# A change to a kernel

A Trainium2 kernel in Tile. Each change is traced through the code before it is run; then its result is given, and at the end why.

## The inputs

From the reference program:

~~~python
D_MODEL = 4096
BATCH = 1
SEQ = 256
DEPTH = 2
N_EVEN = (DEPTH + 1) // 2
N_ODD = DEPTH // 2
EPS = 1e-6
ROPE_THETA = 500000.0
HEAD_DIM = 128
ROT_DIM = HEAD_DIM // 4
S5_WIDTH = D_MODEL // 4
S5_GROUP = 16
S5_GROUPS = S5_WIDTH // S5_GROUP
S5_STATE = 64
DIL_PATTERNS = ((128, 1), (512, 4), (2048, 16))
N_DIL = len(DIL_PATTERNS)
DIL_HEADS = D_MODEL // 512
DIL_WIDTH = DIL_HEADS * HEAD_DIM
EVEN_IN = 2 * S5_WIDTH + 3 * N_DIL * DIL_WIDTH + DIL_WIDTH
EVEN_MIX = S5_WIDTH + DIL_WIDTH
MLA_HEADS = D_MODEL // HEAD_DIM
MLA_NOPE = HEAD_DIM - ROT_DIM
MLA_V = HEAD_DIM
Q_RANK = 1536
KV_RANK = 512
IDX_HEADS = D_MODEL // 128
IDX_DIM = 128
IDX_TOPK_MAX = 256
Q_BLOCK = 128
C_WIDTH = MLA_HEADS * MLA_V
ODD_IN = Q_RANK + KV_RANK + ROT_DIM + IDX_DIM + IDX_HEADS + C_WIDTH
kernel_name = 'hybrid_s5_dilated_dsa_trunk'
~~~

The reference program's inputs, by name, type and shape:

~~~text
x: float32 [1, 256, 4096]
even_norm: float32 [1, 4096]
even_w_in: float32 [1, 4096, 12288]
s5_lambda_re: float32 [1, 64, 64]
s5_lambda_im: float32 [1, 64, 64]
s5_log_step: float32 [1, 64]
s5_b_re: float32 [1, 64, 64, 16]
s5_b_im: float32 [1, 64, 64, 16]
s5_c_re: float32 [1, 64, 16, 64]
s5_c_im: float32 [1, 64, 16, 64]
s5_d: float32 [1, 1024]
s5_glu_w: float32 [1, 1024, 1024]
s5_glu_b: float32 [1, 1024]
even_w_out: float32 [1, 2048, 4096]
odd_norm: float32 [1, 4096]
odd_w_in: float32 [1, 4096, 6336]
mla_q_norm: float32 [1, 1536]
mla_kv_norm: float32 [1, 512]
idx_k_norm: float32 [1, 128]
mla_w_uq: float32 [1, 1536, 4096]
mla_w_uk: float32 [1, 512, 32, 96]
mla_w_uv: float32 [1, 512, 32, 128]
idx_w_q: float32 [1, 1536, 4096]
odd_w_out: float32 [1, 4096, 4096]
final_norm: float32 [4096]
~~~

## The kernel

This version passes the check below. Parts that the changes do not touch are left out, as marked.

~~~python
import math
import numpy as np
import concourse.bass as bass
import concourse.tile as tile
from concourse import mybir
F32 = mybir.dt.float32
F32R = mybir.dt.float32r
I32 = mybir.dt.int32
AF = mybir.ActivationFunctionType
OP = mybir.AluOpType
D = 4096
L = 256
EPS = 1e-6
# ... lines 14 to 16 left out
NPAIR = 32
# ... lines 18 to 39 left out
_f = [('ge', 32), ('go', 32), ('gq', 12), ('gkv', 4), ('lre', 32), ('lim', 32), ('lst', 32),
      ('sd', 8), ('nv', 32), ('rope', 128), ('ropi', 192)]
SP = {}
# ... lines 43 to 46 left out
SPW = _o
def _blocks(n):
    k = -(-n // 512)
    out, o = [], 0
    for i in range(k):
        w = min(-(-n // (k * 16)) * 16, n - o)
        out.append((o, w))
        o += w
    return out
def head_cols(h):
    c = []
    for g in range(3):
        for j in range(2):
            b = 2 * S5W + g * 3 * 1024 + j * 1024 + h * HD
            c.append(np.arange(b, b + HD))
    for g in range(3):
        b = 2 * S5W + g * 3 * 1024 + 2 * 1024 + h * HD
        c.append(np.arange(b, b + HD))
    b = 2 * S5W + 9 * 1024 + h * HD
    c.append(np.arange(b, b + HD))
    return np.concatenate(c)
def column_plan():
# ... lines 69 to 81 left out
    for g in range(8):
# ... lines 83 to 85 left out
        uq.append(np.concatenate(c))
# ... lines 87 to 92 left out
def pack_weight(w, chunks, kper, korder=None):
    kt = w.shape[0] // 128
    korder = korder or list(range(kt))
    w3 = w.reshape(kt, 128, w.shape[1])
    out = []
    for cols in chunks:
        for s in range(0, kt, kper):
            blk = w3[korder[s:s + kper]][:, :, cols]
            out.append(blk.transpose(1, 0, 2).reshape(-1))
    return np.concatenate(out)
def lay_out(inp):
# ... lines 104 to 106 left out
    a['xtok'] = np.ascontiguousarray(x)
    a['xT'] = np.ascontiguousarray(x.T.reshape(8, 4, 128, L).transpose(0, 2, 1, 3).reshape(8, 128, 4 * L))
# ... lines 109 to 116 left out
    a['w_uk'] = pack_weight(f['mla_w_uk'][0].reshape(KVR, -1), plan['uk'], 2)
    a['w_uv'] = pack_weight(f['mla_w_uv'][0].reshape(KVR, -1), plan['uv'], 2)
    a['w_odd_out'] = np.concatenate([pack_weight(f['odd_w_out'][0], plan['odd_out'][:3], 1),
                                     pack_weight(f['odd_w_out'][0], plan['odd_out'][3:], 2)])
    sp = np.zeros((128, SPW), np.float32)
    def put(n, v):
        sp[:, SP[n][0]:SP[n][1]] = v
    put('ge', f['even_norm'][0].reshape(32, 128).T)
    put('go', f['odd_norm'][0].reshape(32, 128).T)
    put('gq', f['mla_q_norm'][0].reshape(12, 128).T)
    put('gkv', f['mla_kv_norm'][0].reshape(4, 128).T)
    def pairs(v):
        return v.reshape(NPAIR, 128).T
# ... lines 130 to 132 left out
    put('sd', f['s5_d'][0].reshape(8, 128).T)
# ... lines 134 to 137 left out
    rope = np.concatenate([c, c, -s, s], 1).reshape(2, 128, 64).transpose(1, 0, 2).reshape(128, 128)
    put('rope', rope)
    r2 = rope.reshape(128, 2, 64)
    put('ropi', np.concatenate([np.concatenate([r2[64:, 0]] * 2), r2[:, 1], r2[:, 1]], 1))
    a['sp'] = sp
    i = np.arange(128)[:, None]
    j = np.arange(128)[None, :]
    mk = np.zeros((128, 3, 256), np.float32)
    for g, dil in enumerate((1, 4, 16)):
        same = (i - j) % dil == 0
# ... lines 148 to 151 left out
        mk[:, g, :128] = np.where(off & same, 0.0, NEG)
        mk[:, g, 128:] = np.where((j <= i) & same, 0.0, NEG)
    a['mk'] = mk.reshape(128, 768)
    a['ident'] = np.eye(128, dtype=np.float32)
    def blockdiag(re, im):
        o = np.zeros((128, NPAIR, 2, 32), np.float32)
        for r, v in enumerate((re, im)):
            v4 = v.reshape(NPAIR, 2, 64, 16)
            for half in range(2):
                o[half * 64:(half + 1) * 64, :, r, half * 16:(half + 1) * 16] = v4[:, half].transpose(1, 0, 2)
# ... lines 162 to 168 stand in the diff
    return {k: np.ascontiguousarray(v) for k, v in a.items()}
SHAPES = {
# ... lines 171 to 177 stand in the diff
    def __init__(self, name, w, off, ks, kper, ncols, act, evac, req=None, begin=None):
        self.name, self.w, self.off, self.ks, self.kper, self.ncols = name, w, off, ks, kper, ncols
# ... lines 180 to 183 left out
class Side:
    def __init__(self):
        self.jobs = []
    def add(self, gen, rate=1.0, first=False):
        j = [gen, rate, 0.0, False]
        self.jobs.insert(0, j) if first else self.jobs.append(j)
        return j
# ... lines 191 to 198 left out
    def advance(self):
        for j in list(self.jobs):
            j[2] += j[1]
            while j[2] >= 1.0 and not j[3]:
                j[2] -= 1.0
                self.step(j)
    def finish(self, j):
        while not j[3]:
# ... lines 207 to 210 left out
def _build(nc, tc, t, debug):
    from contextlib import ExitStack
    ctx = ExitStack()
    with ctx:
        cp = ctx.enter_context(tc.tile_pool(name="const", bufs=1))
        big = ctx.enter_context(tc.tile_pool(name="big", bufs=1))
        st = ctx.enter_context(tc.tile_pool(name="stream", bufs=1))
# ... lines 218 to 220 left out
        V, A, G, T, DMA = nc.vector, nc.scalar, nc.gpsimd, nc.tensor, nc.sync
        banks = [ps.tile([128, 512], F32, name=f"bank{i}") for i in range(8)]
        x2d = dr.tile([L, D], F32, name="x2d") if debug is None or 'x2' not in debug else debug['x2']
        gated = dr.tile([128, 2, D], F32, name="gated") if debug is None or 'gate' not in debug else debug['gate']
# ... lines 225 to 231 left out
        sp = cp.tile([128, SPW], F32, name="sp")
        ident = cp.tile([128, 128], F32, name="ident")
# ... lines 234 to 237 left out
        def spc(n, i=None):
            a, b = SP[n]
            return sp[:, a:b] if i is None else sp[:, a + i:a + i + 1]
        rope = spc('rope').rearrange("p (t c) -> p t c", t=2)
        steps = []
        side = Side()
        def add_chunk(c):
            n = len(c.ks) // c.kper
# ... lines 246 to 257 stand in the diff
                cs = slice(k * wd // parts, (k + 1) * wd // parts)
                DMA.dma_start(r[:, cs], src[:, cs])
            raw[i] = r
        def split(i, parts=1):
            c = steps[i][0]
            wd = c.kper * c.ncols
            r = raw.pop(i)
            if c.defer and steps[i][1] >= len(c.ks) // c.kper - c.defer:
                h = u['f'].tile([128, wd], F32R, name="dh", bufs=c.defer)
                l = u['f'].tile([128, wd], F32R, name="dl", bufs=c.defer)
            else:
                h = st.tile([128, wd], F32R, name="wh", tag="wh", bufs=3)
# ... lines 270 to 277 stand in the diff
                nb = len(c.blocks)
                c.banks = [[banks[main_set[(rot['main'] + q * nb + b) % len(main_set)]] for b in range(nb)]
                           for q in range(2)]
                rot['main'] += 2 * nb
            hls = hl.pop(i)
            n = len(c.ks) // c.kper
            if c.half:
                half_products(c, s, hls)
                return
            if not c.defer or s < n - c.defer:
                for q in range(2):
                    products(c, s, q, hls)
                return
            c.kept = getattr(c, 'kept', []) + [(s, hls)]
            products(c, s, 0, hls)
            if last:
                c.mid(c)
                for s, hls in c.kept:
                    products(c, s, 1, hls)
# ... lines 297 to 304 left out
        def products(c, s, q, hls):
            h, l = hls
            tok = slice(q * 128, (q + 1) * 128)
            n = len(c.ks) // c.kper
            for kk in range(c.kper):
                xh, xl = c.act(c.ks[s * c.kper + kk])
                f0 = s == 0 and kk == 0
                l0 = s == n - 1 and kk == c.kper - 1
                b0 = kk * c.ncols
                for b, (o, n_) in enumerate(c.blocks):
                    acc = c.banks[q][b][:, :n_]
                    T.matmul(acc, xh[:, tok], h[:, b0 + o:b0 + o + n_], start=f0, stop=False)
                    T.matmul(acc, xh[:, tok], l[:, b0 + o:b0 + o + n_], start=False, stop=False)
                for b, (o, n_) in enumerate(c.blocks):
                    acc = c.banks[q][b][:, :n_]
                    T.matmul(acc, xl[:, tok], h[:, b0 + o:b0 + o + n_], start=False, stop=l0)
        def split_to(hi, lo, src, scale=None):
            split_all([(hi, lo, src, scale)])
        def split_all(parts):
            for hi, lo, src, scale in parts:
                if scale is None:
                    A.activation(hi, src, AF.Copy)
                else:
                    A.activation(hi, src, AF.Copy, scale=scale)
            for hi, lo, src, scale in parts:
                if scale is None:
                    V.tensor_tensor(lo, src, hi.bitcast(F32), op=OP.subtract)
                else:
                    V.scalar_tensor_tensor(lo, src, scale, hi.bitcast(F32), op0=OP.mult, op1=OP.subtract)
# ... lines 334 to 348 left out
        def rstd_of(y, sums, n):
            v = tmp2[:, 0, :]
            total(v, sums)
            G.tensor_scalar(v, v, 1.0 / n, EPS, op0=OP.mult, op1=OP.add)
            rsqrt(y, v)
        def factor_of(f, sums, n):
# ... lines 355 to 359 left out
            G.tensor_scalar(v, v, EPS, None, op0=OP.add)
# ... lines 361 to 368 left out
        def scaled(d, src, scale, k):
            if k == 0:
                if scale is None:
                    A.activation(d, src, AF.Copy)
                else:
                    A.activation(d, src, AF.Copy, scale=scale)
            elif scale is None:
                V.tensor_copy(d, src)
            else:
                V.tensor_scalar(d, src, scale, None, op0=OP.mult)
# ... lines 379 to 383 left out
        def rope_tabs(n):
            c = rope[:, :, None, 0:32].to_broadcast([128, 2, n, 32])
            s = rope[:, :, None, 32:64].to_broadcast([128, 2, n, 32])
            return c, s
        ep = ctx.enter_context(ExitStack())
        e = ep.enter_context(tc.tile_pool(name="even", bufs=1))
        xh = big.tile([128, 32, L], F32R, name="xh", tag="xh")
        xl = big.tile([128, 32, L], F32R, name="xl", tag="xl")
# ... lines 392 to 405 stand in the diff
                kt = 4 * i + k
                split_to(xh[:, kt, :], xl[:, kt, :], p[:, k * L:(k + 1) * L], spc('ge', kt))
        def sums_gen():
            xt = t['xtok'].rearrange("(t p) c -> p t c", p=128)
            for _ in range(7):
                yield
            for i in range(4):
                g = e.tile([128, 2, 1024], F32, name="xs", tag="A")
                DMA.dma_start(g, xt[:, :, i * 1024:(i + 1) * 1024])
# ... lines 415 to 419 left out
            rstd_of(rstd, ss[:, :, 0:4], D)
            yield
        s5 = {}
        def tiny(name):
            return e.tile([128, NPAIR], F32, name=name)
        def pexp(out, x, a, b, ki, c):
# ... lines 426 to 441 left out
            yield
            V.tensor_copy(ki, b)
# ... lines 444 to 454 stand in the diff
                w[n] = e.tile([128, 2, 4, 32], F32, name="t_" + n, tag=n)
            na, nb = w['m1'][:, 0], w['m1'][:, 1]
            kk, z = w['m2'][:, 0], w['m2'][:, 1]
            s, c = w['sc'][:, 0], w['sc'][:, 1]
            p8 = slice(b4 * 4, b4 * 4 + 4)
            nv = spc('nv')[:, None, :].to_broadcast([128, 4, 32])
            V.tensor_tensor(na, nv, s5['ta'][:, p8, None].to_broadcast([128, 4, 32]), op=OP.mult)
            V.tensor_tensor(nb, nv, s5['tb'][:, p8, None].to_broadcast([128, 4, 32]), op=OP.mult)
# ... lines 463 to 483 left out
            s5['ab', b4] = ab
            yield
            q8 = e.tile([128, 6, 4], F32, name="q8")
            mag, lr, li = s5['mag'][:, p8], s5['lr'][:, p8], spc('lim')[:, p8]
# ... lines 488 to 501 left out
            V.tensor_tensor(ci, ci, tt, op=OP.subtract)
            V.tensor_tensor(ci, ci, den, op=OP.mult)
            yield
            bp = bps.pop(b4)
            if b4 + 1 < 8:
                bp_dma(b4 + 1)
            bb = e.tile([128, 2, 4, 32], F32, name="bb")
            tm = w['n2'][:, 0]
            crb = cr[:, :, None].to_broadcast([128, 4, 32])
            cib = ci[:, :, None].to_broadcast([128, 4, 32])
            G.tensor_tensor(bb[:, 0], bp[:, :, 0], crb, op=OP.mult)
            G.tensor_tensor(tm, bp[:, :, 1], cib, op=OP.mult)
            G.tensor_tensor(bb[:, 0], bb[:, 0], tm, op=OP.subtract)
            G.tensor_tensor(bb[:, 1], bp[:, :, 1], crb, op=OP.mult)
            G.tensor_tensor(tm, bp[:, :, 0], cib, op=OP.mult)
# ... lines 517 to 519 left out
            s5['bb', b4] = bb
        def s5_operands(b4):
            bb = s5.pop(('bb', b4))
            bk = side_bank()
            for r in range(2):
# ... lines 525 to 538 stand in the diff
            tab = e.tile([128, 2, 16, 16], F32, name="tab", bufs=2)
            n2 = e.tile([128, 2, 16, 16], F32, name="n2", tag="n2")
            a2 = ab[:, :, q, 16:32]
            bc = ab[:, 0, q, 0:16]
            bs = ab[:, 1, q, 0:16]
            G.tensor_tensor(tab, a2[:, :, :, None].to_broadcast([128, 2, 16, 16]),
                            bc[:, None, None, :].to_broadcast([128, 2, 16, 16]), op=OP.mult)
            for r in range(2):
                G.tensor_tensor(n2[:, r], a2[:, 1 - r, :, None].to_broadcast([128, 16, 16]),
                                bs[:, None, :].to_broadcast([128, 16, 16]), op=OP.mult)
            G.tensor_tensor(tab[:, 0], tab[:, 0], n2[:, 0], op=OP.subtract)
            G.tensor_tensor(tab[:, 1], tab[:, 1], n2[:, 1], op=OP.add)
            s5['tab', p] = tab.rearrange("p r a b -> p r (a b)")
        def s5_prep():
            for _ in range(5):
# ... lines 554 to 556 left out
            w5 = e.tile([128, 4, NPAIR], F32, name="w5", tag="sc")
            dt, a, b, cc = (w5[:, k] for k in range(4))
            ki = e.tile([128, NPAIR], I32, name="s5ki", tag="n2")
            s5.update(lr=lr, mag=mag, ta=ta, tb=tb)
            yield from pexp(dt, spc('lst'), a, b, ki, cc)
            G.tensor_scalar(lr, spc('lre'), -1e-4, None, op0=OP.min)
            G.tensor_tensor(ta, lr, dt, op=OP.mult)
            yield from pexp(mag, ta, a, b, ki, cc)
            G.tensor_tensor(ta, spc('lim'), dt, op=OP.mult)
# ... lines 566 to 572 left out
            G.tensor_tensor(tb, ta, a, op=OP.subtract)
# ... lines 574 to 577 left out
        def s5_main(stage):
            for i in range(4):
                bk = side_bank()
                for k in range(2):
                    ct = 2 * i + k
                    for q in range(2):
                        T.transpose(bk[:, k * L + q * 128:k * L + (q + 1) * 128],
                                    stage[:, q, ct * 128:(ct + 1) * 128], ident)
# ... lines 586 to 592 stand in the diff
            for b4 in range(8):
# ... lines 594 to 600 stand in the diff
                        s5_angle_table(p + 1)
                    tab = s5.pop(('tab', p))
                    bk = side_bank()
                    bu = bk.rearrange("p (r c) -> p r c", r=2)
                    for r in range(2):
                        T.matmul(bu[:, r], stk[0:96, 0, j, r * 128:(r + 1) * 128], stk[0:96, 1, j, :], start=True, stop=True)
                    m1 = e.tile([128, 2, L], F32, name="m1", tag="m1")
                    m2 = e.tile([128, 2, L], F32, name="m2", tag="m2")
                    sc = e.tile([128, 2, L], F32, name="sc", tag="sc")
# ... lines 610 to 615 stand in the diff
                    yield
# ... lines 617 to 629 stand in the diff
                else:
                    yield
                bk = side_bank()
# ... lines 633 to 648 stand in the diff
            cur['yl'] = big.tile([128, 8, L], F32R, name="yl", tag="mla")
            for k in range(0, 8, 2):
                split_to(cur['yh'][:, k:k + 2, :], cur['yl'][:, k:k + 2, :], yT[:, k:k + 2, :], 0.5)
                yield
        def even_head(h, stage):
            zs = stage[:, :, 1152:1280]
            mx = e.tile([128, 2, 3], F32, name="mx")
            sm = e.tile([128, 4, 2], F32, name="sm")
            v6 = stage[:, :, 0:768].rearrange("p t (n c) -> p t n c", n=6)[:, :, :, 0:32]
            c6, s6 = rope_tabs(6)
            for q in range(2):
                rr = e.tile([128, 2, 6, 32], F32, name="rr", tag="n2")
                rope_to(G, v6[:, q], rr[:, 0], rr[:, 1], c6[:, q], s6[:, q])
                if q == 0:
# ... lines 663 to 668 stand in the diff
            S = e.tile([128, 3, 384], F32, name="S", tag="SP", bufs=2)
            qk = {}
            def tr(g):
                bk = side_bank()
                for a in range(2):
                    for q in range(2):
                        T.transpose(bk[:, a * L + q * 128:a * L + (q + 1) * 128],
                                    stage[:, q, (2 * g + a) * 128:(2 * g + a + 1) * 128], ident)
                o = e.tile([128, 2, L], F32, name="qkT", bufs=2)
                A.activation(o, bk.rearrange("p (a c) -> p a c", a=2), AF.Copy)
                qk[g] = o
            def score(g):
# ... lines 681 to 684 left out
                V.tensor_tensor_reduce(S[:, g, 0:128], bk[:, 0:128], mk[:, g, 128:256], 1.0, NEG,
                                       OP.add, OP.max, mx[:, 0, g:g + 1])
                V.tensor_tensor_reduce(S[:, g, 128:384], bk[:, 128:384], mk[:, g, :], 1.0, NEG,
# ... lines 688 to 697 left out
            V.tensor_scalar(sm[:, 0], sm[:, 0], -SCALE, None, op0=OP.mult)
            A.activation(S[:, :, 0:128], S[:, :, 0:128], AF.Exp, bias=sm[:, 0, 0:1], scale=SCALE,
# ... lines 700 to 705 stand in the diff
            yield
            PT = e.tile([128, 3, 384], F32, name="PT", tag="SP", bufs=2)
            for g in range(3):
                bk = side_bank()
                for a in range(3):
                    T.transpose(bk[:, a * 128:(a + 1) * 128], S[:, g, a * 128:(a + 1) * 128], ident)
                A.activation(PT[:, g, :], bk[:, :384], AF.Copy)
                yield
            bk = side_bank()
            for g in range(3):
                T.matmul(bk[:, 0:128], PT[:, g, 0:128], stage[:, 0, 768 + g * 128:896 + g * 128],
                         start=(g == 0), stop=(g == 2))
            for g in range(3):
                for a in range(2):
                    T.matmul(bk[:, 128:256], PT[:, g, 128 + a * 128:256 + a * 128],
                             stage[:, a, 768 + g * 128:896 + g * 128],
# ... lines 722 to 728 left out
            for q in range(2):
                T.transpose(bk[:, q * 128:(q + 1) * 128], ob[:, q], ident)
            split_to(mhb[:, h, :], mlb[:, h, :], bk[:, :L])
            yield
        cur = {}
        def act_x(k):
            return xh[:, k, :], xl[:, k, :]
        woff = 0
        def req_u(k):
            while cur['xdone'] < k // 4:
                side.step(cur['x'])
        def x_gen():
            cur['xdone'] = 0
# ... lines 742 to 768 stand in the diff
            def f(c):
                u0 = 8 * i
# ... lines 771 to 781 left out
                for h in range(NH_E):
                    if u0 <= 10 * h + 9 < u0 + 8:
                        half = ring[:, :, 10 * (h % 2):10 * (h % 2) + 10, :].rearrange("p t n c -> p t (n c)")
                        cur['head', h] = side.add(even_head(h, half), 0.56, first=True)
            return f
        for i in range(10):
            add_chunk(Chunk(f'h{i}', 'w_even_in', woff, list(range(32)), 1, 1024, act_x, evac_heads(i)))
            woff += D * 1024
        def evac_z(c):
            side.finish(cur['head', NH_E - 1])
            side.finish(s5['job'])
# ... lines 793 to 805 left out
        def begin_glu():
            gb = e.tile([128, 1024], F32, name="gb", tag="SP", bufs=2)
            DMA.dma_start(gb, t['glub'].to_broadcast([128, 1024]))
            cur['gb'] = gb
        def evac_glu(c):
# ... lines 811 to 813 left out
            for q in range(2):
                for b in range(2):
                    src = c.banks[q][b]
                    tg = ('tab', 'tab', 'm1', 'm2')[2 * q + b]
                    th = e.tile([128, 512], F32, name="gt", tag=tg, bufs=2 if tg == 'tab' else 1)
                    V.tensor_tensor(th, src, gb[:, b * 512:(b + 1) * 512], op=OP.add)
                    A.activation(th, th, AF.Tanh, scale=0.5)
                    ths.append((th, z[:, q, b * 512:(b + 1) * 512]))
            mha = big.tile([128, 8, L], F32R, name="mha", tag="mha")
            mla = big.tile([128, 8, L], F32R, name="mla", tag="mla")
            cur['mha'], cur['mla'] = mha, mla
            cur['adone'] = 0
            def aout():
# ... lines 827 to 831 left out
                for i in range(4):
                    bk = side_bank()
                    for k in range(2):
                        ct = 2 * i + k
                        for q in range(2):
                            T.transpose(bk[:, k * L + q * 128:k * L + (q + 1) * 128],
                                        z[:, q, ct * 128:(ct + 1) * 128], ident)
# ... lines 839 to 841 left out
                    split_to(mha[:, 2 * i:2 * i + 2, :], mla[:, 2 * i:2 * i + 2, :], tm)
# ... lines 843 to 848 left out
        def act_mix(k):
            if k < 8:
                return cur['mha'][:, k, :], cur['mla'][:, k, :]
            return mhb[:, k - 8, :], mlb[:, k - 8, :]
        def req_mix(k):
            if k < 8:
                while cur['adone'] <= k or (k == 7 and not cur['aj'][3]):
                    side.step(cur['aj'])
        xres = {}
        def req_eo(i):
            def f(k):
                req_mix(k)
                if k == (7 if i == 0 else 9):
                    r = e.tile([128, 2, 1024], F32, name="x2s", tag="AB"[i % 2])
                    DMA.dma_start(r, t['xtok'].rearrange("(t p) c -> p t c", p=128)[:, :, i * 1024:(i + 1) * 1024])
                    xres[i] = r
            return f
        def evac_eo(i):
            def f(c):
                if i >= 2:
                    side.finish(cur['x2j', i - 2])
                if i == 0:
                    cur['x2h'] = big.tile([128, 32, L], F32R, name="x2h", tag="xh")
                    cur['x2l'] = big.tile([128, 32, L], F32R, name="x2l", tag="xl")
# ... lines 873 to 879 left out
                def g():
                    for q in range(2):
                        sq = e.tile([128, 1024], F32, name="sq", tag="SP", bufs=2)
                        A.activation(sq, r[:, q], AF.Square, accum_out=ss[:, q, i:i + 1])
                    yield
                    for u in range(4):
                        bk = side_bank()
                        for k in range(2):
                            ct = 2 * u + k
                            for q in range(2):
                                T.transpose(bk[:, k * L + q * 128:k * L + (q + 1) * 128],
                                            r[:, q, ct * 128:(ct + 1) * 128], ident)
# ... lines 892 to 904 left out
        od = {}
# ... lines 906 to 938 left out
        def evac_a1(c):
# ... lines 940 to 942 left out
            od['mk'] = o.tile([128, 128], F32, name="cmask")
# ... lines 944 to 946 left out
            stage = o.tile([128, 2, 1024], F32, name="a1", tag="A", bufs=2)
            evac_scaled(c, lambda q: stage[:, q], None)
            def g():
                for q in range(2):
                    sq = o.tile([128, 1024], F32, name="sq")
# ... lines 952 to 955 left out
        def evac_a2(c):
            o = od['p']
            stage = o.tile([128, 2, 1024], F32, name="a2", tag="A", bufs=2)
            evac_scaled(c, lambda q: stage[:, q], None)
            def g():
                for q in range(2):
                    sq = o.tile([128, 1024], F32, name="sq")
                    for k in range(2):
                        cs = slice(512 * k, 512 * k + 512)
                        A.activation(sq[:, cs], stage[:, q, cs], AF.Square, accum_out=ss[:, q, 1 + k:2 + k])
# ... lines 966 to 969 left out
                yield from cq_split(stage, 0, 4, 8, norm_col)
                for q in range(2):
                    V.tensor_scalar(stage[:, q, 512:1024], stage[:, q, 512:1024], fkv[:, q:q + 1], None, op0=OP.mult)
                yield
                yield from cq_split(stage, 512, 4, 12, norm_col)
            od['j2'] = side.add(g(), 0.5)
        def evac_a3(c):
            o = od['p']
            stage = o.tile([128, 2, 192], F32, name="a3")
            evac_scaled(c, lambda q: stage[:, q], None)
# ... lines 980 to 983 left out
            def g():
                for q in range(2):
                    sq = o.tile([128, 1024], F32, name="sq")
                    A.activation(sq[:, 0:HD], stage[:, q, c_ki:c_wi], AF.Square, accum_out=ss[:, q, 4:5])
# ... lines 988 to 991 left out
                for q in range(2):
                    V.tensor_scalar(krope[:, q], stage[:, q, c_kr:c_ki], rstd[:, q:q + 1], None, op0=OP.mult)
                    V.scalar_tensor_tensor(kn[:, q], stage[:, q, c_ki:c_wi], fki[:, q:q + 1], od['gki'],
                                           op0=OP.mult, op1=OP.mult)
                    V.tensor_scalar(wi[:, q], stage[:, q, c_wi:c_wi + NH], rstd[:, q:q + 1],
# ... lines 997 to 1004 left out
                for q in range(2):
                    T.transpose(bk[:, q * 128:(q + 1) * 128], kn[:, q], ident)
                A.activation(kiT, bk[:, :L], AF.Copy)
# ... lines 1008 to 1012 left out
                A.activation(od['wi0'][0:64], wi[64:128, 0, 0:16], AF.Copy)
                A.activation(od['wi0'][64:128], wi[64:128, 0, 16:32], AF.Copy)
                yield
                od['cqp'] = o.tile([128, 12, 128], F32R, name="cqp")
                for k, tl in enumerate('hl'):
                    cs = slice(64 * k, 64 * k + 64)
                    G.tensor_copy(od['cqp'][:, 0:8, cs], od['ca_' + tl][:, :, 64:128])
                    G.tensor_copy(od['cqp'][:, 8:12, cs], od['cb_' + tl][:, 0:4, 64:128])
# ... lines 1021 to 1023 left out
        add_chunk(Chunk('a2', 'w_odd_in', D * 1024, list(range(32)), 1, 1024, act_x2, evac_a2))
        add_chunk(Chunk('a3', 'w_odd_in', 2 * D * 1024, list(range(32)), 4, 192, act_x2, evac_a3))
        off = D * (2048 + 192)
# ... lines 1027 to 1046 left out
        def gate_chunk(i):
            add_chunk(Chunk(f'g{i}', 'w_odd_in', goff + i * D * 1024, list(range(32)), 1, 1024, act_x2, evac_gate(i)))
        gate_chunk(0)
        def idx_all():
            o = od['p']
            qt = {}
            def tr(p):
                stage = od['iq', p // 4]
                j = p % 4
                bk = side_bank()
                for k, u0 in enumerate((j, 4 + j, 8 + j)):
                    T.transpose(bk[:, k * 128:(k + 1) * 128], stage[:, u0 * 128:(u0 + 1) * 128], ident)
                qt[p] = o.tile([128, 384], F32, name="iqT", bufs=2)
                A.activation(qt[p], bk[:, :384], AF.Copy)
            def score(p):
                q = qt.pop(p)
                rl = o.tile([128, 640], F32, name="irl", bufs=2)
                bk = side_bank()
                T.matmul(bk[:, 0:128], q[:, 0:128], od['kiT'][:, 0:128], start=True, stop=True)
                T.matmul(bk[:, 128:384], q[:, 128:256], od['kiT'], start=True, stop=True)
                A.activation(rl[:, 0:384], bk[:, :384], AF.Relu)
                bk = side_bank()
                T.matmul(bk[:, 0:256], q[:, 256:384], od['kiT'], start=True, stop=True)
                A.activation(rl[:, 384:640], bk[:, :256], AF.Relu)
                for k, (d, s0, s1, w) in enumerate(((od['acc0'], 0, 128, od['wi0'][:, p:p + 1]),
                                                    (od['acc'][:, 128:384], 128, 384, od['wi'][:, 1, p:p + 1]),
                                                    (od['acc'][:, 128:384], 384, 640, od['wi'][:, 1, 16 + p:17 + p]))):
                    if p == 0 and k < 2:
                        V.tensor_scalar(d, rl[:, s0:s1], w, None, op0=OP.mult)
                    else:
                        V.scalar_tensor_tensor(d, rl[:, s0:s1], w, d, op0=OP.mult, op1=OP.add)
            for p in range(NH // 2 + 1):
                if p < NH // 2:
# ... lines 1080 to 1086 stand in the diff
                    yield
                if p > 0:
                    score(p - 1)
                    yield
        def begin_iq(i):
            def f():
                if i == 0:
                    o = od['p']
                    side.finish(od['j3'])
                    od['acc'] = o.tile([128, 384], F32, name="iacc")
# ... lines 1097 to 1103 stand in the diff
                o = od['p']
# ... lines 1105 to 1111 stand in the diff
                for b in range(2):
                    scaled(stage[:, (1 + b) * 512:(2 + b) * 512], c.banks[1][b], None, b % 2)
                r1 = o.tile([128, 3, 4, 32], F32, name="ir1")
                r2 = o.tile([128, 3, 4, 32], F32, name="ir2")
                v = stage.rearrange("p (t n c) -> p t n c", t=3, n=4)[:, :, :, 0:32]
                tab = spc('ropi').rearrange("p (t c) -> p t c", t=3)
# ... lines 1118 to 1124 stand in the diff
        def topk():
            o = od['p']
            while not od['ij'][3]:
                yield
            acc, cm = od['acc'], od['mk']
            ah = o.tile([128, 128], F32, name="ah")
            A.activation(ah[64:128], od['acc0'][0:64], AF.Copy)
# ... lines 1132 to 1161 left out
        def open_u():
# ... lines 1163 to 1168 left out
            oh = big.tile([128, 32, L], F32R, name="oh", tag="xh")
            ol = big.tile([128, 32, L], F32R, name="ol", tag="xl")
# ... lines 1171 to 1174 left out
            for kb in u['k']:
                V.tensor_copy(kb[:, :, :, 96:128], krope[:, :, None, :].to_broadcast([128, 2, 4, 32]))
# ... lines 1177 to 1181 left out
        def evac_uk(g):
            def f(c):
                kb = u['k'][g % 2]
                for q in range(2):
                    src = c.banks[q][0][:, :384].rearrange("p (h c) -> p h c", h=4)
                    if q == 0:
                        A.activation(kb[:, q, :, 0:96], src, AF.Copy)
                    else:
                        V.tensor_copy(kb[:, q, :, 0:96], src)
            return f
        def evac_uv(g):
            def f(c):
                while g >= 3 and u['pv'] < 4 * (g - 2):
# ... lines 1195 to 1199 left out
                DMA.dma_start(gt, gated[:, :, g * 512:(g + 1) * 512])
# ... lines 1201 to 1203 left out
        def evac_uq(g):
            def f(c):
# ... lines 1206 to 1208 left out
                while g >= 2 and u['tr'] < 4 * (g - 1):
# ... lines 1210 to 1219 left out
        def mla_all():
            p = u['p']
            st_ = {}
            def s_tr(h):
                q4, ks = u['q', h // 4], u['k'][h // 4 % 2]
                bk = side_bank()
                for q in range(2):
                    T.transpose(bk[:, q * 128:(q + 1) * 128], q4[:, q, h % 4], ident)
                for q in range(2):
                    T.transpose(bk[:, L + q * 128:L + (q + 1) * 128], ks[:, q, h % 4], ident)
                o = p.tile([128, 2, L], F32, name="uqk", bufs=2)
                A.activation(o, bk.rearrange("p (a c) -> p a c", a=2), AF.Copy)
# ... lines 1232 to 1249 left out
            def s_pt(h):
                S, sm = st_['S', h]
                bk = side_bank()
                for a in range(3):
                    T.transpose(bk[:, a * 128:(a + 1) * 128], S[:, a * 128:(a + 1) * 128], ident)
# ... lines 1255 to 1257 left out
            def s_pv(h):
# ... lines 1259 to 1262 left out
                hs = slice((h % 4) * 128, (h % 4 + 1) * 128)
# ... lines 1264 to 1272 left out
            def s_ot(h):
                ob = st_.pop(('ob', h))
                bk = side_bank()
                for q in range(2):
                    T.transpose(bk[:, q * 128:(q + 1) * 128], ob[:, q], ident)
                split_to(u['oh'][:, h, :], u['ol'][:, h, :], bk[:, :L])
                u['odone'] = h + 1
            stages = [s_tr, s_sc, s_pt, s_pv, s_ot]
            for k in range(NH + len(stages) - 1):
                while k < NH and u['ready'] <= k // 4:
                    yield
                if k == 0:
                    for _ in range(4):
# ... lines 1286 to 1302 left out
        def req_oo(i):
            c0, c1 = OUT_COLS[i]
# ... lines 1305 to 1311 stand in the diff
                        u['stack'] = ctx.enter_context(ExitStack())
                        u['f'] = u['stack'].enter_context(tc.tile_pool(name="final", bufs=1))
                        for q in range(2):
                            for b in range(2):
                                fin[q, b] = big.tile([128, 2048], F32, name=f"x3_{q}{b}",
                                                     tag=('mha', 'mla', 'mhb', 'mlb')[2 * q + b])
# ... lines 1318 to 1320 left out
                    DMA.dma_start(r, xd[:, :, c0:c1])
# ... lines 1322 to 1324 left out
                    DMA.dma_start(gf, t['gfin'][:, c0:c1].to_broadcast([128, c1 - c0]))
# ... lines 1326 to 1335 left out
        def add_residual(c, i, q):
            c0, c1 = OUT_COLS[i]
            r, gf = fin['r', i][:, q], fin['g', i]
            parts = []
            for b, (o, n) in enumerate(c.blocks):
# ... lines 1341 to 1344 left out
                parts.append((d, gf[:, o:o + n]))
            return parts
        def finish_token(c, q):
            c0, c1 = OUT_COLS[4]
            d, r, gg = out_col(q, c0, c1), fin['r', 4][:, q], fin['g', 4]
            V.tensor_tensor(d, c.banks[q][0], r, op=OP.add)
# ... lines 1351 to 1362 stand in the diff
                    V.scalar_tensor_tensor(o, o, y, gg, op0=OP.mult, op1=OP.mult)
                elif k % 2 == 0:
                    V.tensor_scalar(o, o, y, None, op0=OP.mult)
                else:
                    A.activation(o, o, AF.Copy, scale=y)
                if k != 3:
                    p0 = 3072 if k == 4 else p0
                    (A if k == 1 else DMA).dma_start(t['out'][q * 128:(q + 1) * 128, p0:p1], out_col(q, p0, p1))
        def evac_oo(i):
            def f(c):
# ... lines 1373 to 1375 left out
                parts = add_residual(c, i, 0) + add_residual(c, i, 1)
                def g():
                    for d, gg in parts:
# ... lines 1379 to 1383 left out
        for i, (c0, c1) in enumerate(OUT_COLS):
            c = Chunk(f'oo{i}', 'w_odd_out', off, list(range(32)), 1 if i < 3 else 2, c1 - c0, act_o, evac_oo(i),
                      req=req_oo(i), begin=begin_oo(i))
            if i == 4:
                c.defer, c.mid = DEFER, lambda c: finish_token(c, 0)
# ... lines 1389 to 1402 stand in the diff
        warm = e.tile([128, 512], F32, name="warm", tag="m1")
        V.memset(warm, 0.0)
        for _ in range(3):
            T.matmul(banks[7], warm[:, 0:128], warm, start=True, stop=True)
# ... lines 1407 to 1424 stand in the diff
            matmul(i)
            if last:
# ... lines 1427 to 1429 left out
def kernel(**inputs):
# ... lines 1431 to 1438 left out
    t['out'] = nc.dram_tensor("out", (L, D), F32, kind="ExternalOutput").ap()
    build(nc, t)
    r = run_bass_kernel_spmd(nc, [arrays], core_ids=[0])
    return r.results[0]["out"].reshape(1, L, D)
~~~

## The check

Each version is built for the chip and then run in the instruction-level simulator with its race detector on. The run must end, and the outputs must be finite and agree with the reference within bounds. A version can fail by a data race, a semaphore race, a deadlock, NaN or inf, wrong values, a read of memory that it has not written, or a refusal by the build. The simulator fills memory that was never written with NaN and refuses most reads of bytes that still belong to an earlier tile. Tile gives a tile its slot at its first write; tiles of one tag take their slots in the order in which the code first writes them, while other ready work may be reordered; a deadlock over slots is found when the kernel is built. The race detector takes semaphore waits and drains, with what follows from them, as order. Queue order serves between TensorE's matmuls and transposes, except in the row-tile case below; on another engine it does not order a compute instruction's write after an earlier compute instruction's read, whatever the distance. It also counts as data races, when nothing orders them, two engines on one PSUM bank and 32-partition quadrant, reads included; two matmuls from different row tiles of one tiling mode into one bank and quadrant; and two Pool instructions in which different Q7 cores both read or both write the same 16 partitions, the cores being counted from each operand's start partition. A wait on an engine's compute instruction covers its earlier compute instructions. Most reads of SBUF or PSUM bytes last written under another tensor's name are refused, padding included.

## Change 1, to the kernel above

~~~diff
--- before.py
+++ after.py
@@ -162,7 +162,9 @@
         return o
     a['bpad'] = np.ascontiguousarray(
         blockdiag(f['s5_b_re'][0], f['s5_b_im'][0]).reshape(128, 8, 256).transpose(1, 0, 2))
-    a['cpad'] = blockdiag(f['s5_c_re'][0].transpose(0, 2, 1), f['s5_c_im'][0].transpose(0, 2, 1)).reshape(128, 2048)
+    a['cpad'] = np.ascontiguousarray(
+        blockdiag(f['s5_c_re'][0].transpose(0, 2, 1), f['s5_c_im'][0].transpose(0, 2, 1))
+        .reshape(128, 8, 256).transpose(1, 0, 2))
     a['glub'] = f['s5_glu_b'][0].reshape(1, 1024)
     a['gkidx'] = f['idx_k_norm'][0].reshape(1, HD)
     a['gfin'] = f['final_norm'].reshape(1, D)
@@ -171,7 +173,7 @@
     'xtok': (L, D), 'xT': (8, 128, 1024), 'w_even_in': (D * 12288,), 'w_glu': (1024 * 1024,),
     'w_even_out': (2048 * D,), 'w_odd_in': (D * 6336,), 'w_iq': (QR * D,), 'w_uq': (QR * D,),
     'w_uk': (KVR * 3072,), 'w_uv': (KVR * D,), 'w_odd_out': (D * D,), 'sp': (128, SPW),
-    'mk': (128, 768), 'ident': (128, 128), 'bpad': (8, 128, 256), 'cpad': (128, 2048),
+    'mk': (128, 768), 'ident': (128, 128), 'bpad': (8, 128, 256), 'cpad': (8, 128, 256),
     'glub': (1, 1024), 'gkidx': (1, HD), 'gfin': (1, D),
 }
 class Chunk:
@@ -246,12 +248,13 @@
             for i in range(n):
                 steps.append((c, i, i == 0, i == n - 1))
         raw, hl = {}, {}
+        now = [0]
         def n_steps(c):
             return len(c.ks) // c.kper
         def dma(i, parts=1):
             c, s, _, _ = steps[i]
             wd = c.kper * c.ncols
-            r = st.tile([128, wd], F32, name="wr", tag="wr", bufs=3)
+            r = st.tile([128, wd], F32, name="wr", tag="wr", bufs=4)
             o = c.off + s * 128 * wd
             src = t[c.w][o:o + 128 * wd].rearrange("(p c) -> p c", p=128)
             for k in range(parts):
@@ -270,8 +273,15 @@
                 l = st.tile([128, wd], F32R, name="wl", tag="wl", bufs=3)
             for k in range(parts):
                 cs = slice(k * wd // parts, (k + 1) * wd // parts)
-                split_to(h[:, cs], l[:, cs], r[:, cs])
+                A.activation(h[:, cs], r[:, cs], AF.Copy)
             hl[i] = (h, l)
+            def low():
+                for k in range(parts):
+                    cs = slice(k * wd // parts, (k + 1) * wd // parts)
+                    V.tensor_tensor(l[:, cs], r[:, cs], h[:, cs].bitcast(F32), op=OP.subtract)
+            if parts > 1:
+                low()
+            return low
         def matmul(i):
             c, s, first, last = steps[i]
             if first:
@@ -392,14 +402,14 @@
         mhb = big.tile([128, 8, L], F32R, name="mhb", tag="mhb")
         mlb = big.tile([128, 8, L], F32R, name="mlb", tag="mlb")
         mk = cp.tile([128, 3, 256], F32, name="mk", tag="mk")
-        cpad = big.tile([128, NPAIR, 2, 32], F32, name="cpad", tag="mha")
+        sfs = big.tile([128, 4, 2, L], F32, name="sfs", tag="mha")
         stk = big.tile([128, 2, 4, L], F32R, name="stk", tag="mla")
         yT = e.tile([128, 8, L], F32, name="yT", tag="B")
         xpiece = {}
         def x_dma(i, k0=0, k1=4):
             if k0 == 0:
                 xpiece[i] = e.tile([128, 1024], F32, name="xp", tag="SP", bufs=2)
-            DMA.dma_start(xpiece[i][:, k0 * L:k1 * L], t['xT'][i][:, k0 * L:k1 * L])
+            (A if i == 0 else DMA).dma_start(xpiece[i][:, k0 * L:k1 * L], t['xT'][i][:, k0 * L:k1 * L])
         def x_split(i, k0=0, k1=4):
             p = xpiece[i]
             for k in range(k0, k1):
@@ -444,11 +454,13 @@
             V.tensor_scalar(ki, ki, 23, None, op0=OP.logical_shift_left)
             V.tensor_tensor(out, out, ki.bitcast(F32), op=OP.mult)
             yield
-        bps = {}
+        bps, cbs = {}, {}
         def bp_dma(b4):
             bp = e.tile([128, 4, 2, 32], F32, name="bp")
             DMA.dma_start(bp, t['bpad'][b4].rearrange("p (a r c) -> p a r c", a=4, r=2))
-            bps[b4] = bp
+            cb = e.tile([128, 4, 2, 32], F32, name="cb", bufs=3)
+            DMA.dma_start(cb, t['cpad'][b4].rearrange("p (a r c) -> p a r c", a=4, r=2))
+            bps[b4], cbs[b4] = bp, cb
         def s5_tables(b4):
             w = {}
             for n in ('m1', 'm2', 'sc', 'n2'):
@@ -525,14 +537,14 @@
                 T.transpose(bk[:, r * 128:(r + 1) * 128], bb[:, r].rearrange("p a c -> p (a c)"), ident)
             hi = e.tile([128, 2, L], F32R, name="uhl")
             for w, (src, second, low) in enumerate(((bk[:, 0:L], 1, 2), (yT[:, b4, :], 2, 1))):
-                A.activation(hi[:, w], src, AF.Copy)
-                for j in range(4):
-                    A.activation(stk[0:32, w, j, :], src[32 * j:32 * j + 32], AF.Copy)
-                for j in range(4):
-                    rows = slice(32 * j, 32 * j + 32)
-                    V.tensor_tensor(stk[32 * low:32 * low + 32, w, j, :], src[rows], hi[rows, w].bitcast(F32), op=OP.subtract)
+                lo = e.tile([128, L], F32R, name="ulo")
+                split_to(hi[:, w], lo, src)
+                yield
+                for k, part in ((0, hi[:, w]), (low, lo)):
+                    for j in range(4):
+                        A.activation(stk[32 * k:32 * k + 32, w, j, :], part[32 * j:32 * j + 32].bitcast(F32), AF.Copy)
+                    yield
                 G.tensor_copy(stk[32 * second:32 * second + 32, w], stk[0:32, w])
-                yield
         def s5_angle_table(p):
             ab = s5['ab', p // 4]
             q = p % 4
@@ -586,7 +598,6 @@
                 A.activation(yT[:, 2 * i:2 * i + 2, :], bk.rearrange("p (k c) -> p k c", k=2), AF.Copy)
                 yield
             yield from s5_tables(0)
-            V.tensor_scalar(cpad[:, :, 1], cpad[:, :, 1], -1.0, None, op0=OP.mult)
             yield from s5_operands(0)
             s5_angle_table(0)
             yield
@@ -594,7 +605,7 @@
                 if b4 + 1 < 8:
                     for _ in s5_tables(b4 + 1):
                         yield
-                sfs = []
+                G.tensor_scalar(cbs[b4][:, :, 1], cbs[b4][:, :, 1], -1.0, None, op0=OP.mult)
                 for j in range(4):
                     p = 4 * b4 + j
                     if p + 1 < NPAIR:
@@ -610,6 +621,7 @@
                     cc = tab[:, 0:1, :].to_broadcast([128, 2, L])
                     V.tensor_tensor(m1, bu, cc, op=OP.mult)
                     V.tensor_tensor(m2[:, 0], bu[:, 1], tab[:, 1], op=OP.mult)
+                    yield
                     V.tensor_tensor(m2[:, 1], bu[:, 0], tab[:, 1], op=OP.mult)
                     V.tensor_tensor(m1[:, 0], m1[:, 0], m2[:, 0], op=OP.add)
                     V.tensor_tensor(m1[:, 1], m1[:, 1], m2[:, 1], op=OP.subtract)
@@ -617,13 +629,14 @@
                     mg = s5['mag'][:, p:p + 1].to_broadcast([128, L])
                     for r in range(2):
                         V.tensor_tensor_scan(sc[:, r], mg, m1[:, r], 0.0, op0=OP.mult, op1=OP.add)
-                    sf = e.tile([128, 2, L], F32, name="sf", bufs=4)
+                    yield
+                    sf = sfs[:, j]
                     V.tensor_tensor(sf, sc, cc, op=OP.mult)
                     V.tensor_tensor(m2[:, 0], sc[:, 1], tab[:, 1], op=OP.mult)
+                    yield
                     V.tensor_tensor(m2[:, 1], sc[:, 0], tab[:, 1], op=OP.mult)
                     V.tensor_tensor(sf[:, 0], sf[:, 0], m2[:, 0], op=OP.subtract)
                     V.tensor_tensor(sf[:, 1], sf[:, 1], m2[:, 1], op=OP.add)
-                    sfs.append(sf)
                     yield
                 if b4 + 1 < 8:
                     yield from s5_operands(b4 + 1)
@@ -633,16 +646,18 @@
                 for r in range(2):
                     for j in range(4):
                         rows = slice(32 * j, 32 * j + 32)
-                        T.matmul(bk[rows, :L], cpad[:, 4 * b4 + j, r, :], sfs[j][:, r, :], start=(r == 0), stop=(r == 1))
+                        T.matmul(bk[rows, :L], cbs[b4][:, j, r, :], sfs[:, j, r, :], start=(r == 0), stop=(r == 1))
                 y = yT[:, b4, :]
                 V.scalar_tensor_tensor(y, y, spc('sd', b4), bk[:, :L], op0=OP.mult, op1=OP.add)
                 yield
                 g1 = e.tile([128, L], F32, name="g1", tag="m1")
                 g2 = e.tile([128, L], F32, name="g2", tag="m2")
                 A.activation(g1, y, AF.Square)
+                yield
                 V.tensor_scalar(g1, g1, 0.044715, 1.0, op0=OP.mult, op1=OP.add)
                 V.tensor_tensor(g1, g1, y, op=OP.mult)
                 A.activation(g2, g1, AF.Tanh, scale=math.sqrt(2.0 / math.pi))
+                yield
                 V.scalar_tensor_tensor(y, g2, 1.0, y, op0=OP.add, op1=OP.mult)
                 yield
             cur['yh'] = big.tile([128, 8, L], F32R, name="yh", tag="mha")
@@ -663,6 +678,7 @@
                     yield
             zt = e.tile([128, 2, 128], F32, name="zt", tag="ob")
             A.activation(zt, zs, AF.Tanh, scale=0.5)
+            yield
             V.scalar_tensor_tensor(zs, zt, 1.0, zs, op0=OP.add, op1=OP.mult)
             yield
             yield
@@ -700,6 +716,7 @@
                          accum_out=sm[:, 1, 0:1])
             A.activation(S[:, :, 128:384], S[:, :, 128:384], AF.Exp, bias=sm[:, 0, 1:2], scale=SCALE,
                          accum_out=sm[:, 1, 1:2])
+            yield
             V.reciprocal(sm[:, 2], sm[:, 1])
             V.tensor_scalar(sm[:, 2], sm[:, 2], 0.5, None, op0=OP.mult)
             yield
@@ -742,27 +759,24 @@
             for i in range(1, 8):
                 if i + 1 < 8:
                     x_dma(i + 1)
-                p = xpiece[i].rearrange("p (k c) -> p k c", k=4)
-                G.tensor_tensor(p, p, spc('ge')[:, 4 * i:4 * i + 4, None].to_broadcast([128, 4, L]), op=OP.mult)
-                yield
                 for k in (0, 2):
-                    kt = slice(4 * i + k, 4 * i + k + 2)
-                    split_to(xh[:, kt, :], xl[:, kt, :], p[:, k:k + 2])
-                cur['xdone'] = i
-                yield
+                    split_all([(xh[:, 4 * i + j, :], xl[:, 4 * i + j, :], xpiece[i][:, j * L:(j + 1) * L], spc('ge', 4 * i + j))
+                               for j in (k, k + 1)])
+                    if k == 2:
+                        cur['xdone'] = i
+                    yield
         def begin_u():
             cur['xdone'] = 0
             s5['prep'] = side.add(s5_prep(), 0.6)
             cur['sums'] = side.add(sums_gen(), 0.8)
-            cur['x'] = side.add(x_gen(), 1.0)
+            cur['x'] = side.add(x_gen(), 0.7, first=True)
         def evac_u(c):
             side.finish(cur['sums'])
             side.finish(s5['prep'])
             stage = e.tile([128, 2, 1024], F32, name="ustage", tag="A")
             evac_scaled(c, lambda q: stage[:, q], rstd)
-            DMA.dma_start(cpad, t['cpad'].rearrange("p (a r c) -> p a r c", a=NPAIR, r=2))
             DMA.dma_start(mk, t['mk'].rearrange("p (g c) -> p g c", g=3))
-            s5['job'] = side.add(s5_main(stage), 0.5)
+            s5['job'] = side.add(s5_main(stage), 0.96)
         add_chunk(Chunk('u', 'w_even_in', 0, list(range(32)), 1, 1024, act_x, evac_u, req=req_u, begin=begin_u))
         woff = D * 1024
         def evac_heads(i):
@@ -1080,7 +1094,7 @@
                     while od['iready'] <= p // 4:
                         yield
                     if p % 4 == 0:
-                        for _ in range(5):
+                        while now[0] < od['iat'] + 4:
                             yield
                     tr(p)
                     od['itr'] = p + 1
@@ -1097,7 +1111,7 @@
                     od['acc0'] = o.tile([128, 128], F32, name="iacc0")
                     G.memset(od['acc'][0:64, 0:128], 0.0)
                     od['iready'] = od['itr'] = 0
-                    od['ij'] = side.add(idx_all(), 1.4)
+                    od['ij'] = side.add(idx_all(), 1.0)
             return f
         def evac_iq(i):
             def f(c):
@@ -1105,7 +1119,7 @@
                 while i >= 2 and od['itr'] < 4 * (i - 1):
                     side.step(od['ij'])
                 stage = o.tile([128, 1536], F32, name="iqs", tag="Q", bufs=2)
-                lo = o.tile([64, 2, 512], F32, name="iqlo")
+                lo = o.tile([64, 2, 512], F32, name="iqlo", tag="sq")
                 for b in range(2):
                     A.activation(lo[:, b], c.banks[0][b][64:128, :], AF.Copy)
                     V.tensor_tensor(stage[64 * b:64 * b + 64, 0:512], c.banks[0][b][0:64, :], lo[:, b], op=OP.add)
@@ -1118,7 +1132,7 @@
                 rope_to(G, v, r1, r2, tab[:, :, None, 0:32].to_broadcast([128, 3, 4, 32]),
                         tab[:, :, None, 32:64].to_broadcast([128, 3, 4, 32]))
                 od['iq', i] = stage
-                od['iready'] = i + 1
+                od['iready'], od['iat'] = i + 1, now[0]
                 if i == 3:
                     od['tk'] = side.add(topk(), 1.0)
             return f
@@ -1305,7 +1319,7 @@
             def f(k):
                 while u['odone'] <= k:
                     side.step(u['j'])
-                if k == 20:
+                if k == (8 if i == 4 else 20):
                     if i == 0:
                         side.finish(u['j'])
                         u['stack'].close()
@@ -1351,12 +1365,12 @@
             V.scalar_tensor_tensor(r, d, 1.0, d, op0=OP.mult, op1=OP.mult, accum_out=ss[:, q, 7:8])
             v, y, a = tmp2[:, 0, q:q + 1], rstd[:, q:q + 1], tmp2[:, 3, q:q + 1]
             V.tensor_reduce(v, ss[:, q, :], op=OP.add, axis=mybir.AxisListType.X)
-            G.tensor_scalar(v, v, 1.0 / D, EPS, op0=OP.mult, op1=OP.add)
+            V.tensor_scalar(v, v, 1.0 / D, EPS, op0=OP.mult, op1=OP.add)
             G.tensor_tensor(y, v, mhalf[:, 0:1], op=OP.pow)
-            G.tensor_tensor(a, y, y, op=OP.mult)
-            G.tensor_tensor(a, a, v, op=OP.mult)
-            G.tensor_scalar(a, a, -0.5, 1.5, op0=OP.mult, op1=OP.add)
-            G.tensor_tensor(y, y, a, op=OP.mult)
+            V.tensor_tensor(a, y, y, op=OP.mult)
+            V.tensor_tensor(a, a, v, op=OP.mult)
+            V.tensor_scalar(a, a, -0.5, 1.5, op0=OP.mult, op1=OP.add)
+            V.tensor_tensor(y, y, a, op=OP.mult)
             for k, (p0, p1) in enumerate(((0, 1024), (1024, 2048), (2048, 3072), (3072, 3584), (3584, 4096))):
                 o = out_col(q, p0, p1)
                 if k == 4:
@@ -1389,14 +1403,15 @@
             add_chunk(c)
             off += D * (c1 - c0)
         a0, b0 = SP['ge']
-        DMA.dma_start(sp[:, a0:b0], t['sp'][:, a0:b0])
         x_dma(0, 0, 1)
+        A.dma_start(sp[:, a0:b0], t['sp'][:, a0:b0])
         dma(0, 2)
+        dma(1, 2)
         x_dma(0, 1, 4)
-        DMA.dma_start(sp[:, b0:], t['sp'][:, b0:])
-        dma(1)
         dma(2)
         x_dma(1)
+        dma(3)
+        DMA.dma_start(sp[:, b0:], t['sp'][:, b0:])
         DMA.dma_start(ident, t['ident'])
         G.memset(mhalf, -0.5)
         A.activation(tmp2[:, 0, :], mhalf, AF.Exp)
@@ -1407,18 +1422,20 @@
         x_split(0, 0, 1)
         split(0, 2)
         x_split(0, 1, 4)
-        split(1)
+        split(1, 2)
         n = len(steps)
         for i in range(n):
             c, s, first, last = steps[i]
-            if i + 2 < n:
-                split(i + 2)
-            if i + 3 < n:
-                dma(i + 3)
+            now[0] = i
+            low = split(i + 2) if i + 2 < n else None
+            if i + 4 < n:
+                dma(i + 4)
             if first and c.begin:
                 c.begin()
             if not ((first or last) and n_steps(c) >= 8):
                 side.advance()
+            if low:
+                low()
             if c.req:
                 for kk in range(c.kper):
                     c.req(c.ks[s * c.kper + kk])
~~~

### Trace

1. Hunks in order.
- `cpad` becomes (8, 128, 256) in `lay_out` and `SHAPES`.
- `now = [0]` is added, and `wr` goes from 3 to 4 bufs.
- `split` does the ACT half and returns `low`, the V half, which it runs itself when `parts > 1`.
- `sfs` replaces `cpad` in tag `mha`, and the first `x_dma` moves to the A queue.
- `bp_dma` also loads `cb`, bufs 3.
- `s5_operands` stages through `hi` and a new `ulo`, with more yields.
- `s5_main` negates `cbs[b4]`, writes `sfs[:, j]` and gains yields.
- `even_head` gains two yields.
- `x_gen` scales through `split_all`, and rates and job position change.
- `idx_all` waits on `now`, and `iqlo` joins tag `sq`.
- `req_oo` loads chunk 4's residual at k 8.
- `finish_token` moves small ops from G to V.
- The prologue and the main loop are re-ordered.

2. Does the `cpad` layout keep its values? Before: `[128, 2048]` viewed as (a=32, r, c), read at pair `4*b4+j`. Now the 2048 columns are cut into 8 blocks of 256, and block b4 holds pairs 4*b4 to 4*b4+3 as (a=4, r, c). Pair 0 reads block 0 j=0; pair 17 reads block 4 j=1; pair 31 reads block 7 j=3. `cbs[b4][:, j, r, :]` is [128, 32], the same operand. The sign flip was once for all pairs; now `G.tensor_scalar(cbs[b4][:, :, 1], ...)` runs once per b4, before that block's matmuls. It is an SBUF operand, legal on Pool.

3. Do three `cb` slots suffice? `s5_tables(b4)` calls `bp_dma(b4 + 1)`. While pairs of b4=0 run, `s5_tables(1)` has loaded block 2, so blocks 0, 1, 2 are live. At b4=1 block 3 takes block 0's slot, whose matmuls were emitted at the end of trip 0. At b4=6 `s5_tables(7)` loads nothing. The call for block 0 is in lines left out, where `bps[0]` must already be filled; `cbs[0]` is filled by the same call.

4. Is `sfs` safe as one tile over all eight blocks? `sf = sfs[:, j]` is [128, 2, 256], written whole by `V.tensor_tensor(sf, sc, cc...)` before its updates. The block's matmuls read `sfs[:, j, r, :]` after all four. Block b4+1's j=0 write follows in code order, so Tile makes it wait for the matmuls. With `sfs = []` gone, the name resolves to the closure. Size 4*2*256*4 = 8192 bytes equals `mha`; `yh`, the next tenant, is first written after the last matmul.

5. Space while the even pool is open: `sf` gave back 4*2048 bytes; `cb` takes 3*1024, `ulo` 1024, the extra `wr` 4096. The sum is 0. In the odd pool `iqlo` (4096 bytes) folds into `sq` (4096), which offsets `wr`. The sums for the later pools cannot be formed from printed lines.

6. Is the postponed `low()` sound? At i=0: `split(2)` writes h by ACT, `dma(4)` takes the slot of raw 0 (both halves of split 0 emitted in the prologue because parts=2), then `low()` reads raw 2. Live raws are 2, 3, 4, within 4 slots. At a middle i the same three are live; at the end `low` is None. `matmul(i)` reads `hl[i]` two trips after both halves were emitted. The prologue emits dma 0, 1, 2, 3 and splits 0 and 1, matching the loop start. `wl` tiles are still first written in step order.

7. `x_gen`: `spc('ge', kt)` is a [128,1] scalar for ACT scale and for `scalar_tensor_tensor`, as `x_split` uses. `xdone = i` is set after the k=2 pair is emitted, so `req_u` never passes early. `SP` holds pieces i and i+1 in two slots. The `ge` columns now come on the A queue, and the rest of `sp` later, ahead of its readers in code; Tile orders the readers after the DMA.

8. `s5_operands`: `split_to(hi[:, w], lo, src)` reads the bank before the yield; afterwards only `hi` and `lo` are read. w=0: hi rows go to `stk[0:32]`, lo rows to `stk[64:96]` (low=2), and the Pool copy fills `stk[32:64]`. w=1: lo to `[32:64]`, the copy to `[64:96]`. Products are hi*hi, hi*lo and lo*hi, as before. All 96 rows are written before the matmuls read `stk[0:96]`, and the previous block's matmuls come earlier in code.

9. Does a new yield leave a bank exposed? `m2[:, 0]` reads `bu[:, 1]`, then `yield`, then `m2[:, 1]` reads `bu[:, 0]`. `bu` is a view of a persistent bank. If other jobs take enough side banks in that gap to come round, their later writes would replace `bu` in program order, and the values would be wrong. The `side_bank` rotation length is left out. In an ordinary advance `even_head` at 0.56 usually makes one step in that gap, taking few banks. `side.finish(...)` on a head could take several at an evacuation, if s5 stands just there. No printed line shows the collision; the place stays open.

10. Can the `now` gate spin? `evac_iq(i)` steps `ij` while `itr < 4*(i-1)`, with `now` fixed. An iq chunk is 12 k-tiles of 1024 columns, taken as 12 steps, with 10 advances. Let evac 0 be at step a. Tag p=0 passes at a+4; at rate 1.0 tr0 falls at a+4, tr1 a+5, score0 a+6, tr2 a+7, tr3 a+9. So `itr`=4 before evac 1 (a+12). p=4 passes at a+16, tr7 at a+22. Evac 2 at a+24 wants 4; evac 3 at a+36 wants 8. Neither loop enters the gate. After evac 3 the gate opens at a+40; a `finish` on that job sooner would hang, but such a call would stand in lines left out.

11. `iqlo` in tag `sq`: each instance is written by ACT and read by V in the same evacuation, so the slot frees without needing a later `sq`. All 64 partitions and both halves are written before the read.

12. Head yields: `zt` held over one yield delays only `ob`, and its reader does not need `ob`. `S` and `PT` share two slots, so S of head h+1 ahead of PT of head h would block. Heads enter at least one chunk apart, 30 advances at 0.56, about 16 steps; PT comes at about a dozen steps on the printed yields, so it is emitted first.

13. `req_oo`: k=8 occurs for i=4 with kper 2, at step 4. Slots there free by evacuation work of chunk 3 that depends on nothing in chunk 4. `finish_token`: [128,1] SBUF operands on V with the same arithmetic; Tile inserts the waits around the one remaining G `pow`.

14. Weighing: the layouts, slots, split order and gate counts close on printed lines. The riskiest new access is the read of `bu[:, 0]` after a yield; it rests on the side-bank rotation, which is not shown, and a wrong value would be its form. The second is an early `finish` against the `now` gate. Neither is shown to be met, so the forecast is a pass, with the `c.banks`-free side rotation and the sparse 0.56 head steps as the support.

Verdict before the run: it passes the check (chance of passing: 71 in 100).

### Result

The version passed the check. It also gave the right result on a Trainium2 chip.

## Why change 1 passed

A near version deadlocked:

~~~text
DeadlockException: Deadlock detected!
Tile cb_1476 (needed by I-1477, InstDMACopy from kernel.py::462) is waiting for a slot of tag 'cb' (without tag= or offset=, a tile's tag is its name) of pool 'even' (bufs=2); all of that tag's slots are held by cb_1151, cb_391.
Tile tab_1695 (needed by I-1697, InstTensorTensor from kernel.py::556) is waiting for a slot of tag 'tab' (without tag= or offset=, a tile's tag is its name) of pool 'even' (bufs=2); all of that tag's slots are held by tab_1331, tab_1540.
If the tiles on a line above must be live at the same time, raise bufs= for their tag or give some of them another tag.
  line 1457, in kernel: build(nc, t)
[cut]
~~~

From that version to this one:

~~~diff
--- before.py
+++ after.py
@@ -459,5 +459,5 @@
             bp = e.tile([128, 4, 2, 32], F32, name="bp")
             DMA.dma_start(bp, t['bpad'][b4].rearrange("p (a r c) -> p a r c", a=4, r=2))
-            cb = e.tile([128, 4, 2, 32], F32, name="cb", bufs=2)
+            cb = e.tile([128, 4, 2, 32], F32, name="cb", bufs=3)
             DMA.dma_start(cb, t['cpad'][b4].rearrange("p (a r c) -> p a r c", a=4, r=2))
             bps[b4], cbs[b4] = bp, cb
~~~

`bp_dma` runs one block ahead inside `s5_tables`, and `s5_tables(b4 + 1)` runs at the head of trip b4. Block b4+2 is therefore first written before the `T.matmul(... cbs[b4][:, j, r, :] ...)` that closes trip b4. Blocks b4, b4+1 and b4+2 are live together, and `cb = e.tile(..., bufs=3)` gives each a slot.

The near version had `bufs=2`. By the message, `cb_1476` waited while `cb_391` and `cb_1151` held both slots; by code order these are likely blocks 2, 0 and 1. Block 0's slot is released only after its last reader, at the end of trip 0, later in the code than the waiting DMA.

The message also shows `tab_1695` waiting on `tab_1331` and `tab_1540`, so the pairs leading to that reader had stopped as well. The link is likely the `DMA` queue: weight loads issued behind the blocked `cb` copy hold up the main matmuls, and with them the in-order TensorE work that the pairs need. The message does not print that link.

By the code order, three `cb` tiles are first written before the oldest one's last read, and by the message two slots were too few for them. The one-line diff ties the failure to that count. The count alone is no general law: `bp` has one slot (pool `even`, `bufs=1`), and `bp_dma(b4 + 1)` writes the next `bp` ahead of the `G.tensor_tensor(bb[:, 0], bp[:, :, 0], ...)` that reads the old one, yet this version passes. A write that waits for a slot deadlocks only where the old tile's readers in turn depend on that write itself or wait for work held up behind it.

The trace in hindsight. The forecast was right. Step 3 decided it: it counted blocks 0, 1 and 2 live during trip 0 and matched them to three slots, the count that the near version lacked. Recounted: step 5's 8192 bytes against 3072 + 1024 + 4096, and step 10's tr0 at a+4 and tr7 at a+22.

The pass settles the open doubts of steps 9 and 10 for this build: the check met no overwritten `bu` and no endless gate. Step 9's rotation length, step 10's chunk stepping and possible early `finish`, step 12's dozen steps to `PT` and step 13's freed slots rested on left-out lines. Step 14's "`c.banks`-free side rotation" was a guess.

To carry over. When a load that was resident becomes a per-block prefetch, list the prefetch call and the last reader of each block in code order, and, to be safe, give the tag as many slots as blocks first written before the oldest block's last read. With fewer slots the prefetch waits, and it deadlocks if the oldest block's readers need work held up behind it.
